# A change to a kernel

A Trainium2 kernel in raw Bass. Each change is traced through the code before it is run; then its result is given, and at the end why.

## The inputs

From the reference program:

~~~python
D_MODEL = 1024
BATCH = 1
SEQ = 256
DEPTH = 2
N_Q_HEADS = 16
N_KV_HEADS = 4
HEAD_DIM = D_MODEL // N_Q_HEADS
Q_PER_KV = N_Q_HEADS // N_KV_HEADS
WINDOW = 128
ATTN_BLOCK = 128
QKV_WIDTH = (N_Q_HEADS + 2 * N_KV_HEADS) * HEAD_DIM
N_BUCKETS = 32
MAX_DISTANCE = 128
SSM_EXPAND = 2
D_INNER = SSM_EXPAND * D_MODEL
SSM_HEAD_DIM = 64
N_SSM_HEADS = D_INNER // SSM_HEAD_DIM
N_SSM_GROUPS = 4
SSM_HEADS_PER_GROUP = N_SSM_HEADS // N_SSM_GROUPS
D_STATE = 128
CONV_WIDTH = 4
SSM_CHUNK = 128
D_XBC = D_INNER + 2 * N_SSM_GROUPS * D_STATE
D_IN_PROJ = D_INNER + D_XBC + N_SSM_HEADS
D_FF = 7 * D_MODEL // 2
N_EXPERTS = 8
TOP_K = 2
N_ATTN_LAYERS = (DEPTH + 1) // 2
N_SSM_LAYERS = DEPTH // 2
NORM_EPS = 1e-6
kernel_name = 'swa_sink_ssd_moe_hybrid'
_drawn_inputs = setup_inputs
def setup_inputs(seed: int = 0) -> dict:
    key = jax.random.key(seed)
    ks = jax.random.split(key, 24)
    f32 = jnp.float32
    nrm = lambda k, shape, sc: jax.random.normal(k, shape, f32) * sc
    na, nm = N_ATTN_LAYERS, N_SSM_LAYERS
    dt0 = jnp.exp(jax.random.uniform(ks[13], (nm, N_SSM_HEADS), f32)
                  * (math.log(0.1) - math.log(0.001)) + math.log(0.001))
    dt0 = jnp.maximum(dt0, 1e-4)
    return {
        'x': nrm(ks[0], (BATCH, SEQ, D_MODEL), 1.0),
        'c': nrm(ks[1], (BATCH, D_MODEL), 1.0),
        'ada_w': nrm(ks[2], (DEPTH, D_MODEL, 6 * D_MODEL), D_MODEL ** -0.5),
        'ada_b': nrm(ks[3], (DEPTH, 6 * D_MODEL), 0.02),
        'norm_gain': 1.0 + nrm(ks[4], (DEPTH, 2, D_MODEL), 0.1),
        'rel_bias': nrm(ks[5], (N_BUCKETS, N_Q_HEADS), 0.5),
        'attn_w_qkv': nrm(ks[6], (na, D_MODEL, QKV_WIDTH), D_MODEL ** -0.5),
        'attn_q_gain': 1.0 + nrm(ks[7], (na, HEAD_DIM), 0.1),
        'attn_k_gain': 1.0 + nrm(ks[8], (na, HEAD_DIM), 0.1),
        'attn_sinks': nrm(ks[9], (na, N_Q_HEADS), 0.5),
        'attn_w_o': nrm(ks[10], (na, N_Q_HEADS * HEAD_DIM, D_MODEL), (N_Q_HEADS * HEAD_DIM) ** -0.5),
        'ssm_w_in': nrm(ks[11], (nm, D_MODEL, D_IN_PROJ), D_MODEL ** -0.5),
        'ssm_conv_w': nrm(ks[12], (nm, CONV_WIDTH, D_XBC), CONV_WIDTH ** -0.5),
        'ssm_conv_b': nrm(ks[14], (nm, D_XBC), 0.02),
        'ssm_dt_bias': dt0 + jnp.log(-jnp.expm1(-dt0)),
        'ssm_a_log': jnp.log(jax.random.uniform(ks[15], (nm, N_SSM_HEADS), f32, 1.0, 16.0)),
        'ssm_d': 1.0 + nrm(ks[16], (nm, N_SSM_HEADS), 0.1),
        'ssm_norm_w': 1.0 + nrm(ks[17], (nm, D_INNER), 0.1),
        'ssm_w_out': nrm(ks[18], (nm, D_INNER, D_MODEL), D_INNER ** -0.5),
        'ffn_w_gu': nrm(ks[19], (na, D_MODEL, 2 * D_FF), D_MODEL ** -0.5),
        'ffn_w_down': nrm(ks[20], (na, D_FF, D_MODEL), D_FF ** -0.5),
        'moe_w_router': nrm(ks[21], (nm, D_MODEL, N_EXPERTS), D_MODEL ** -0.5),
        'moe_w_gu': nrm(ks[22], (nm, N_EXPERTS, D_MODEL, 2 * D_FF), D_MODEL ** -0.5),
        'moe_w_down': nrm(ks[23], (nm, N_EXPERTS, D_FF, D_MODEL), D_FF ** -0.5),
    }
def setup_inputs(seed=0):
    import zlib
    import numpy as np
    out = dict(_drawn_inputs(seed))
    spreads = {}
    factors = {'ssm_conv_b': 3.14, 'attn_sinks': 2.727}
    for name, (base, spread) in spreads.items():
        noise = np.random.default_rng([zlib.crc32(name.encode()), seed]).standard_normal(out[name].shape)
        drawn = base * np.exp(spread * noise) if base else spread * noise
        out[name] = jnp.asarray(drawn.astype(out[name].dtype))
    for name, factor in factors.items():
        out[name] = (out[name] * factor).astype(out[name].dtype)
    return out
~~~

## The kernel

This version passes the check below. Parts that the changes do not touch are left out, as marked.

~~~python
import math
import numpy as np
import concourse.bass as bass
from concourse import mybir
P = 128
D = 1024
SEQ = 256
T = SEQ // P
KD = D // P
HEADS, KV, HD = 16, 4, 64
GQ = HEADS // KV
QKV = (HEADS + 2 * KV) * HD
# ... lines 13 to 24 left out
HALF = 512
# ... lines 26 to 32 left out
EARLY = {"qkv": 3, "wo": 4, "ffn": 2, "proj": 3, "wout": 4}
# ... lines 34 to 38 left out
    if dist < exact:
        return dist
    return min(BUCKETS - 1, exact + int(math.log(dist / exact) / math.log(MAXDIST / exact) * (BUCKETS - exact)))
def shape_constants():
    i = np.arange(P)
    square = np.zeros((P, 6, P), np.float32)
    square[:, 5] = np.eye(P)[::-1]
    square[:, 0] = np.eye(P)
    square[:, 1] = 1
    square[:, 2] = i[:, None] <= i[None]
    square[:, 3] = i[:, None] < i[None]
    square[:, 4] = i[None]
    table = np.zeros((BUCKETS + 1, 3 * P), np.float32)
    for j in range(3 * P):
        dist = 2 * P - 1 - j
        table[bucket_of(dist) if 0 <= dist < WINDOW else BUCKETS, j] = 1
    return square.reshape(P, 6 * P), table
def build(nc, A, out, square_in, table_in, overflow_at=P, debug=None):
    f32, f32r, i32, u32 = mybir.dt.float32, mybir.dt.float32r, mybir.dt.int32, mybir.dt.uint32
    ACT = mybir.ActivationFunctionType
    ALU = mybir.AluOpType
    AX = mybir.AxisListType
    top = [(nc.sbuf_base + 31) // 32 * 32]
    def place(name, shape, dtype=f32, at=None):
        size = int(np.prod(shape[1:])) * 4
        if at is None:
            at = top[0]
            top[0] += (size + 31) // 32 * 32
        return nc.alloc_sbuf_tensor_at(name, shape, dtype, offset=at)
    def area(size):
        top[0] += size
        return top[0] - size
    raw = place("raw", [P, RAW, TW])
    w_hi = place("w_hi", [P, SPLIT, TW], f32r)
    w_lo = place("w_lo", [P, SPLIT, TW], f32r)
    x = place("x", [P, T, D])
    A_AT = area(2 * KD * SEQ * 4)
    U_AT = area(2 * FK * SEQ * 4)
    mod = place("mod", [P, 7, D])
    S_AT = area(2 * D * 4)
    square = place("square", [P, 5, P])
    F_AT = area(4096)
    bias_rows = place("bias_rows", [12, D])
    vecs = place("vecs", [P, P])
    cond = place("cond", [P, KD])
    cond_hi, cond_lo = (place(n, [P, KD], f32r) for n in ("cond_hi", "cond_lo"))
    ss, ms, rs = (place(n, [P, 2]) for n in ("ss", "ms", "rs"))
    flag = place("flag", [1, 1], i32)
    spare = place("spare", [P, 9])
    w_r = place("w_r", [P, KD, EXPERTS])
    comb = place("comb", [P, T, EXPERTS + 1])
    slot_of = place("slot_of", [P, T, EXPERTS + 1])
    assert top[0] <= nc.sbuf_usable_end, top[0]
    ident, ones, tri, tri_strict, column = (square[:, n, :] for n in range(5))
    rel_rows = place("rel_rows", [BUCKETS, HEADS], f32, A_AT + 512)
    vec_rows = place("vec_rows", [P, P], f32, A_AT)
    a_hi = place("a_hi", [P, KD, SEQ], f32r, A_AT)
    a_lo = place("a_lo", [P, KD, SEQ], f32r, A_AT + KD * SEQ * 4)
    ada = place("ada", [P, 2, D], f32, S_AT)
    hm = place("hm", [P, T, D], f32, S_AT)
    h_hi = place("h_hi", [P, FK, SEQ], f32r, U_AT)
    h_lo = place("h_lo", [P, FK, SEQ], f32r, U_AT + FK * SEQ * 4)
# ... lines 101 to 108 stand in the diff
    sc = place("sc", [P, 2, GQ * 2 * P], f32, U_AT + 40960)
    qk_square = place("qk_square", [P, T, HEADS * HD], f32, U_AT + 40960)
    p_t = [place("p_t0", [P, 1, GQ * P], f32, U_AT + 53248), place("p_t1", [P, 2, GQ * P], f32, U_AT + 49152)]
    k2 = place("k2", [P, T, KV, 2, HD], f32, U_AT + 53248)
    sinks = place("sinks", [P, HEADS], f32, F_AT)
    qk_gain = place("qk_gain", [P, 2, HD], f32, F_AT + 64)
    relb = place("relb", [BUCKETS + 1, HEADS], f32, F_AT + 576)
    table = place("table", [BUCKETS + 1, 3 * P], f32, F_AT + 640)
    reltab = place("reltab", [HEADS, 3 * P], f32, F_AT + 2176)
    NQK = HEADS + KV
    qk_ss = place("qk_ss", [P, T, NQK], f32, F_AT + 3712)
    stat = place("stat", [P, 2, 4, GQ], f32, F_AT + 3872)
    z_s = place("z_s", [P, T, DI], f32, U_AT)
    xbc = place("xbc", [P, T, XBC], f32, U_AT + 16384)
    b_t = place("b_t", [P, SG, SEQ], f32, U_AT + 40960)
    c_t = place("c_t", [P, SG, SEQ], f32, U_AT + 45056)
    u_pad = place("u_pad", [P, 2, 2, SEQ + TAPS], f32, S_AT)
    cv = place("cv", [P, 2, 2, SEQ], f32, U_AT + 49152)
    dec = place("dec", [P, 2, HG * P], f32, U_AT + 49152)
    xd = place("xd", [P, 2, HG * SHD], f32, A_AT)
    xde = place("xde", [P, 2, HG * SHD], f32, A_AT + 4096)
    y_tmp = place("y_tmp", [P, HG * SHD], f32, S_AT)
    y_sq = place("y_sq", [P, HG * SHD], f32, S_AT + 2048)
    state = place("state", [P, SG, HG * SHD], f32, A_AT + 8192)
    w_dt = place("w_dt", [P, KD, SH], f32, F_AT)
    w_dt_hi = place("w_dt_hi", [P, KD, SH], f32r, S_AT + 4160)
    w_dt_lo = place("w_dt_lo", [P, KD, SH], f32r, S_AT + 5184)
    srow = place("srow", [P, 3, SH], f32, F_AT + 1024)
    dt = place("dt", [P, T, SH], f32, F_AT + 1408)
    dt_a = place("dt_a", [P, T, SH], f32, F_AT + 1664)
    dt_e = place("dt_e", [P, T, SH], f32, F_AT + 1920)
    acs = place("acs", [P, 2 * T, SH], f32, F_AT + 2176)
    acs_e = place("acs_e", [P, T, SH], f32, F_AT + 2688)
    end_e = place("end_e", [P, T, SH], f32, F_AT + 2944)
    cbm = place("cbm", [P, P], f32, F_AT + 3200)
    yss = place("yss", [P, T, SG], f32, F_AT + 3712)
    y_hi = place("y_hi", [P, DI // P, SEQ], f32r, A_AT)
    y_lo = place("y_lo", [P, DI // P, SEQ], f32r, U_AT)
    EH = FK * P * 4
    e_hi = place("e_hi", [P, FK, P], f32r, U_AT)
    e_lo = place("e_lo", [P, FK, P], f32r, U_AT + EH)
    t_hi = place("t_hi", [P, T, D], f32r, U_AT + 2 * EH)
    t_lo = place("t_lo", [P, T, D], f32r, U_AT + 2 * EH + 8192)
    y_sum = place("y_sum", [P, T, D], f32, U_AT + 2 * EH + 16384)
    pick = place("pick", [P, T, P], f32r, U_AT + 2 * EH + 24576)
    put = place("put", [P, T, P], f32r, U_AT + 2 * EH + 25600)
    g_hi = place("g_hi", [P, KD, P], f32r, A_AT)
    g_lo = place("g_lo", [P, KD, P], f32r, A_AT + 4096)
    yd_hi = place("yd_hi", [P, D], f32r, A_AT + 8192)
    yd_lo = place("yd_lo", [P, D], f32r, A_AT + 12288)
    w_r_hi = place("w_r_hi", [P, KD, EXPERTS], f32r, F_AT + 2816)
    w_r_lo = place("w_r_lo", [P, KD, EXPERTS], f32r, F_AT + 3072)
    lg = place("lg", [P, T, EXPERTS], f32, F_AT + 2304)
    mx = place("mx", [P, T, 8], f32, F_AT + 2368)
    mi = place("mi", [P, T, 8], u32, F_AT + 2432)
    mif = place("mif", [P, T, 8], f32, F_AT + 2496)
    oh = place("oh", [P, T, 2, EXPERTS], f32, F_AT + 2560)
    tw = place("tw", [P, T, 3], f32, F_AT + 2688)
    msk = place("msk", [P, T, EXPERTS], f32, F_AT + 2720)
    cmax = place("cmax", [P, 1], f32, F_AT + 2784)
    acc = [nc.alloc_psum_tensor(f"acc{n}", [P, 2 * HALF], f32) for n in range(3)]
    xb = [nc.alloc_psum_tensor(f"xb{n}", [P, HALF], f32) for n in range(2)]
    rel_dram = nc.dram_tensor("rel_scratch", (HEADS, 3 * P), f32, kind="Internal").ap()
    def r32(ap):
        return ap.bitcast(f32)
    sem = nc.alloc_semaphore
    raw_ready = [sem(f"raw_ready{n}") for n in range(RAW)]
    raw_used = sem("raw_used")
    hi_ready = sem("hi_ready")
    w_used = sem("w_used")
    acc_full = sem("acc_full")
    acc_done = [sem(f"acc_done{n}") for n in range(3)]
    xb_full = sem("xb_full")
    xb_done = [sem(f"xb_done{n}") for n in range(2)]
# ... lines 183 to 190 stand in the diff
    ss_ready, ms_ready, root_ready, hm_ready, x_ready = (
        sem(n) for n in ("ss_ready", "ms_ready", "root_ready", "hm_ready", "x_ready"))
# ... lines 193 to 198 stand in the diff
        sem(n) for n in ("z_ready", "u_ready", "cv_ready", "cs_ready", "norm_free"))
    dtv_ready, dte_ready, dta_ready, acs_ready, acse_ready = (
        sem(n) for n in ("dtv_ready", "dte_ready", "dta_ready", "acs_ready", "acse_ready"))
    d_ready, e_ready, mt_ready, y_ready, yss_ready, yms_ready, yroot, yn_ready = (
        sem(n) for n in ("d_ready", "e_ready", "mt_ready", "y_ready", "yss_ready", "yms_ready",
                         "yroot", "yn_ready"))
    t_hi_ready, t_lo_ready, tw_in, tw_exp, mask_ready, route_ready = (
        sem(n) for n in ("t_hi_ready", "t_lo_ready", "tw_in", "tw_exp", "mask_ready", "route_ready"))
    pick_ready, put_ready, yd_hi_ready, yd_lo_ready, final_step = (
        sem(n) for n in ("pick_ready", "put_ready", "yd_hi_ready", "yd_lo_ready", "final_step"))
    def ada_before(s):
        return min(n_ada, s * n_ada // (BODY - KD))
    def ada_after(s):
        return ada_before(s + 1) != ada_before(s)
    n_ada = 6 * KD
    raw0, spl0, pc0, pr0 = {}, {}, {}, {}
    at = [0, 0, 0, 0]
    for stage, raws, splits, pieces, pairs in (
        ("start", 0, 0, 2, 0), ("ada", 2 * KD, 2 * KD, 0, 2), ("norm0", 0, 0, 4, 0),
        ("qkv", 12, 12, 0, 4), ("heads", 0, 0, 6 + 2, 0), ("attend", 4 * KD, 0, 20 + 6, 12),
        ("wo", KD, KD, 0, 2), ("norm1", 0, 0, 4, 0),
        ("ffn", BODY + n_ada, BODY, 2 * FJ + 12, 2 * FJ + 2), ("norm2", 0, 0, 4, 0),
        ("proj", 5 * KD, 5 * KD, 1 + 22 + 1, 10),
        ("ssd", 0, 0, 8, 16), ("ynorm", 0, 0, 8, 0), ("wout", 2 * KD, 2 * KD, 0, 2),
        ("norm3", 0, 0, 4, 0), ("route", 0, 0, 2, 0), ("moe", 0, 0, 0, 0),
    ):
        raw0[stage], spl0[stage], pc0[stage], pr0[stage] = at
        at = [a + b for a, b in zip(at, (raws, splits, pieces, pairs))]
    def body_pieces(mixture):
        after = {}
        for j in range(FJ):
            after.setdefault(KD * (j + 1) + 3, []).extend(("h", j, t) for t in range(1 if mixture else T))
        if mixture:
            for n in range(2 * T):
                after.setdefault(2 * KD + 4 + 2 * n, []).append(("scatter", n // 2, n % 2))
            after.setdefault(3 * KD + 4, []).append(("put",))
            for n in range(4):
                after.setdefault(FJ * KD + 8 + 4 * n, []).append(("gather", n // 2, n % 2))
        else:
            done = 0
            for s in range(BODY):
                if ada_after(s):
                    done += 1
                    if done % KD == 0:
                        c = done // KD - 1
                        after.setdefault(min(s + 1, BODY - 1), []).extend(("ada", c, n) for n in range(2))
        order, n = {}, 0
        for s in sorted(after):
            order[s] = [(n + m, *what) for m, what in enumerate(after[s])]
            n += len(after[s])
        return order
    PIECES = {False: body_pieces(False), True: body_pieces(True)}
    assert sum(len(v) for v in PIECES[True].values()) == 16
    assert sum(len(v) for v in PIECES[False].values()) == 2 * FJ + 12
    def pieces_read_after(mixture, s):
        last = s == BODY - 1
        found = list(PIECES[mixture].get(s - LEAD, []))
        if last:
            for later in range(s - LEAD + 1, BODY):
                found += PIECES[mixture].get(later, [])
        return found
    UNITS = [(g, b) for g in range(KV) for b in range(T)]
# ... lines 261 to 265 left out
    att_piece, out_piece, bias_piece, n = {}, {}, {0: pc0["heads"] + 6}, pc0["attend"]
    for u, (g, b) in enumerate(UNITS):
# ... lines 268 to 272 left out
        if u < KV - 1:
# ... lines 274 to 276 left out
    assert n + 1 == pc0["wo"]
    def turn_piece(t, part):
        return pc0["heads"] + (2 * T + t if part == 2 else 2 * t + part)
# ... lines 280 to 295 left out
    sums_piece = pc0["proj"] + 2
    cv_piece, n = {("f", 0): pc0["proj"] + 1}, pc0["proj"] + 3
# ... lines 298 to 300 left out
    assert n == pc0["ssd"]
# ... lines 302 to 304 left out
    class Body:
        def __init__(self, mixture, e=0, rnd=0):
            self.mixture, self.e = mixture, e
            self.tiles = 1 if mixture else T
            if mixture:
                self.raw = raw0["moe"] + rnd * EXPERTS * BODY
                self.spl = spl0["moe"] + rnd * EXPERTS * BODY
                self.pc = pc0["moe"] + rnd * ROUND_PIECES + 4
                self.pr = pr0["moe"] + rnd * EXPERTS * (FJ + 1)
                self.rnd = rnd
            else:
                self.raw, self.spl, self.pc, self.pr, self.rnd = raw0["ffn"], spl0["ffn"], pc0["ffn"], pr0["ffn"], 0
        def raw_no(self, s):
            extra = 0 if self.mixture else ada_before(s)
            return self.raw + s + extra
        def pair(self, j, t):
            if not self.mixture:
                n = self.pr + T * j + t
                return n % 3, n // 3
            q = 2 if j == FJ else j % 2
            used = pair_uses0[q] + self.rnd * EXPERTS * moe_uses[q] + (0 if j == FJ else j // 2)
            return q, used + self.e * moe_uses[q]
        def full(self, j):
            return self.spl + KD * (j + 1) + self.e * BODY
    def rep(e, per):
        return e * per
    def swiglu_source(w_gu, w_down, s):
        if s < FJ * KD:
            j, k = divmod(s, KD)
            return w_gu[k * P:(k + 1) * P, :].rearrange("p (h n) -> p h n", h=2)[:, :, j * HALF:(j + 1) * HALF]
        k = s - FJ * KD
        return w_down[k * P:(k + 1) * P, :]
    block = nc.Block()
    with block:
        @block.sync
        def _(sp):
            def load(no, src, e=0):
                if no >= RAW:
                    sp.wait_ge(raw_used, no - RAW + 1 + rep(e, BODY))
                dst = raw[:, no % RAW, :]
                if len(src.shape) == 3:
                    dst = dst.rearrange("p (h n) -> p h n", h=src.shape[1])
                sp.dma_start(dst, src).then_inc(raw_ready[no % RAW], 16)
            def row(src, n):
                return bass.AP(src.tensor, src.offset, [[0, P], [1, n]])
            sp.dma_start(square[:, :, :], square_in[:, 0:5 * P].rearrange("p (n m) -> p n m", n=5)).then_inc(ld_square, 16)
            sp.dma_start(reversal, square_in[:, 5 * P:6 * P]).then_inc(ld_square, 16)
            sp.dma_start(vec_rows[0:KD, :], A["c"].rearrange("b (k p) -> (b k) p", p=P)).then_inc(ld_vecs, 16)
            sp.dma_start(vec_rows[KD:KD + TAPS * CH, :], A["ssm_conv_w"][0].rearrange("t (k p) -> (t k) p", p=P)).then_inc(ld_vecs, 16)
            sp.dma_start(vec_rows[KD + TAPS * CH:P, :], A["ssm_conv_b"].rearrange("b (k p) -> (b k) p", p=P)).then_inc(ld_vecs, 16)
            sp.dma_start(table[:, :], table_in).then_inc(ld_tab, 16)
            sp.dma_start(rel_rows[:, :], A["rel_bias"]).then_inc(ld_tab, 16)
            sp.dma_start(bias_rows[:, :], A["ada_b"].rearrange("l (g n) -> (l g) n", n=D)).then_inc(ld_rows, 16)
            sp.dma_start(x[:, :, :], A["x"][0].rearrange("(t p) n -> p t n", p=P)).then_inc(ld_x, 16)
            sp.dma_start(w_r[:, :, :], A["moe_w_router"][0].rearrange("(k p) n -> p k n", p=P)).then_inc(ld_router, 16)
            sp.dma_start(sinks[:, :], row(A["attn_sinks"], HEADS)).then_inc(ld_att, 16)
            sp.dma_start(qk_gain[:, 0, :], row(A["attn_q_gain"], HD)).then_inc(ld_att, 16)
            sp.dma_start(qk_gain[:, 1, :], row(A["attn_k_gain"], HD)).then_inc(ld_att, 16)
            def ada_load(layer, no, i):
                c, k = divmod(i, KD)
                load(no, A["ada_w"][layer, k * P:(k + 1) * P, c * D:(c + 1) * D])
            no = 0
            for i in range(2 * KD):
                ada_load(0, no, i)
                no += 1
                if i == KD:
                    for half in range(2):
                        sp.dma_start(mod[:, 1 + 3 * half, :], row(A["norm_gain"][0, half:half + 1, :], D)).then_inc(ld_gain, 16)
                    sp.wait_ge(xb_done[1], 1)
                    sp.dma_start(rel_dram, reltab[:, :]).then_inc(st_rel, 16)
            w = A["attn_w_qkv"][0]
            for k in range(KD):
                load(no, w[k * P:(k + 1) * P, 0:D])
                no += 1
# ... lines 379 to 391 stand in the diff
                load(no, A["attn_w_o"][0, k * P:(k + 1) * P, :])
                no += 1
            if debug == "x0":
                sp.wait_ge(x_ready, T)
                sp.dma_start(out[0].rearrange("(t p) n -> p t n", p=P), x[:, :, :]).then_inc(st_out, 16)
                sp.wait_ge(st_out, 16)
                return
            n = 0
            for s in range(BODY):
                load(no, swiglu_source(A["ffn_w_gu"][0], A["ffn_w_down"][0], s))
                no += 1
                if s == RAW:
                    sp.wait_ge(hm_ready, 4 * T)
                    for c in range(6):
                        src = A["norm_gain"][1, c // 3:c // 3 + 1, :] if IS_SCALE[c] else A["ada_b"][1:2, c * D:(c + 1) * D]
                        sp.dma_start(mod[:, MOD_SLOT[1][c], :], row(src, D)).then_inc(ld_gain, 16)
                if ada_after(s):
                    ada_load(1, no, n)
                    n += 1
                    no += 1
            if debug == "x1":
                sp.wait_ge(x_ready, 2 * T)
                sp.dma_start(out[0].rearrange("(t p) n -> p t n", p=P), x[:, :, :]).then_inc(st_out, 16)
                sp.wait_ge(st_out, 16)
                return
            w = A["ssm_w_in"][0]
            for i in range(5 * KD):
                g, k = PROJ_GROUPS[i // KD], i % KD
                load(no, w[k * P:(k + 1) * P, g * TW:(g + 1) * TW])
                no += 1
                if i == KD - 1:
                    sp.wait_ge(x_ready, 2 * T)
                    sp.dma_start(w_dt[:, :, :], w[:, 5 * TW:NPROJ].rearrange("(k p) n -> p k n", p=P)).then_inc(ld_mix, 16)
                    for r, name in enumerate(("ssm_dt_bias", "ssm_a_log", "ssm_d")):
                        sp.dma_start(srow[:, r, :], row(A[name], SH)).then_inc(ld_mix, 16)
            sp.wait_ge(norm_free, 1)
            sp.dma_start(mod[:, 0:2, :], bass.AP(A["ssm_norm_w"].tensor, 0, [[0, P], [1, DI]])).then_inc(ld_norm, 16)
            for k in range(2 * KD):
                load(no, A["ssm_w_out"][0, k * P:(k + 1) * P, :])
                no += 1
            if debug == "x2":
                sp.wait_ge(x_ready, 3 * T)
                sp.dma_start(out[0].rearrange("(t p) n -> p t n", p=P), x[:, :, :]).then_inc(st_out, 16)
                sp.wait_ge(st_out, 16)
                return
            assert no == raw0["moe"]
            def experts(rnd):
                with sp.Fori(0, EXPERTS) as e:
                    for s in range(BODY):
                        load(raw0["moe"] + rnd * EXPERTS * BODY + s,
                             swiglu_source(A["moe_w_gu"][0, e], A["moe_w_down"][0, e], s), e)
            experts(0)
            sp.wait_ge(route_ready, 1)
            most = sp.value_load(flag[0:1, 0:1], min_val=0, max_val=SEQ)
            with sp.If(most > overflow_at):
                experts(1)
            sp.wait_ge(x_ready, 3 * T + 1)
            sp.dma_start(out[0].rearrange("(t p) n -> p t n", p=P), x[:, :, :]).then_inc(st_out, 16)
            sp.wait_ge(st_out, 16)
        @block.scalar
        def _(act):
            steps = [0]
            def own(ins):
# ... lines 455 to 469 left out
            def piece(c):
                act.wait_ge(xb_full, c + 1)
                return xb[c % 2]
            def gemm(stage, evacuate, groups, after=None):
# ... lines 474 to 479 left out
                for gi, n_tiles in enumerate(groups):
# ... lines 481 to 490 left out
            def norm_root(n):
                warm(ACT.Sqrt)
                if n == 0:
                    act.wait_ge(ld_x, 16)
# ... lines 495 to 500 left out
            def norm(n, stage):
                if n:
                    norm_root(n)
                for hf in range(2):
                    for t in range(T):
                        b = piece(pc0[stage] + T * hf + t)
# ... lines 507 to 524 left out
            early_hi("qkv")
            norm(0, "norm0")
            def qkv_out(g, pr):
                lo, n = (0, D) if g == 0 else (D, QKV - D)
                for t in range(T):
                    act.activation(qkv[:, t, lo:lo + n], acc[(pr + t) % 3][:, 0:n], ACT.Copy).then_inc(acc_done[(pr + t) % 3], 1)
            QK_PARTS = ((slice(0, HEADS), slice(0, D)), (slice(HEADS, NQK), slice(D, NQK * HD)))
            def qk_squares(part):
                for n in range(pr0["qkv"] + T * part, pr0["qkv"] + T * (part + 1)):
# ... lines 534 to 537 left out
                act.activation(qk_square[:, :, 0:cols.stop - cols.start], qkv[:, :, cols], ACT.Square).then_inc(qk_sq, 1)
# ... lines 539 to 547 left out
            gemm("qkv", qkv_out, (KD, KD // 2), qk_steps)
# ... lines 549 to 562 left out
            def exps(u):
# ... lines 564 to 566 left out
                for i in range(GQ):
# ... lines 568 to 582 left out
            for u in range(8):
# ... lines 584 to 588 left out
                if u < KV - 1:
# ... lines 590 to 597 left out
            def body(B):
                e = B.e
                for s in range(BODY):
# ... lines 601 to 610 left out
                    for c, kind, *which in pieces_read_after(B.mixture, s):
                        c += B.pc
                        if kind == "h":
                            act.wait_ge(xb_full, c + 1 + rep(e, 16))
# ... lines 615 to 617 left out
                        elif kind == "put":
                            act.wait_ge(xb_full, c + 1 + rep(e, 16))
                            act.activation(put[:, :, :], xb[c % 2][:, 0:T * P].rearrange("p (t m) -> p t m", t=T),
                                           ACT.Copy).then_inc(xb_done[c % 2], 1)
                        elif kind == "gather" and which[0] == 0:
                            act.wait_ge(xb_full, c + 1 + rep(e, 16))
# ... lines 624 to 639 left out
            def mixer_steps(i):
                if i == DT_AT - 1:
                    act.wait_ge(ld_mix, 64)
# ... lines 643 to 686 left out
            act.wait_ge(ld_router, 16)
            act.activation(w_r_hi[:, :, :], w_r[:, :, :], ACT.Copy).then_inc(small_hi, 1)
            early_hi("wout")
            def y_turned(q):
                for t in range(T):
                    b = piece(pc0["ynorm"] + T * q + t)
# ... lines 693 to 703 left out
            def first_gather(rnd):
                for q in range(2):
                    c = pc0["moe"] + rnd * ROUND_PIECES + q
# ... lines 707 to 720 left out
        def _(dve):
# ... lines 722 to 740 left out
            def ada_piece(c, n, pc):
                dve.wait_ge(xb_full, pc + 1)
# ... lines 743 to 759 left out
            def norm(n, stage):
# ... lines 761 to 770 left out
                def turned_lo(m):
                    hf, t = divmod(m, T)
                    part = (slice(None), slice(4 * hf, 4 * hf + 4), slice(t * P, (t + 1) * P))
                    piece_lo(pc0[stage] + m, (a_hi[part], a_lo[part]))
# ... lines 775 to 797 left out
            dve.wait_ge(ld_tab, 32)
# ... lines 799 to 825 left out
            early_lo("qkv")
# ... lines 827 to 829 left out
            qk_heads = qkv[:, :, 0:NQK * HD].rearrange("p t (h d) -> p t h d", d=HD)
# ... lines 831 to 840 left out
            def qk_steps(i):
# ... lines 842 to 844 left out
                if i == KD + 2:
                    dve.wait_ge(qk_root, 1)
                    qk_scale(slice(0, HEADS))
                    dve.wait_ge(ld_att, 48)
# ... lines 849 to 851 left out
            gemm("qkv", (KD, KD // 2), qk_steps)
# ... lines 853 to 856 left out
            for t in range(T):
                for twice in range(2):
                    dve.tensor_tensor(k2[:, t, :, twice, :], qk_heads[:, t, HEADS:NQK, :],
                                      qk_gain[:, 1:2, :].to_broadcast([P, KV, HD]), ALU.mult).then_inc(qk_ready, 1)
            def unit_scores(u):
# ... lines 862 to 868 left out
                s3 = sc[:, u % 2, 0:GQ * w].rearrange("p (i m) -> p i m", i=GQ)
                sink = sinks[:, GQ * g:GQ * (g + 1)].rearrange("p (i o) -> p o i", o=2)
                top_, exit_ = (stat[:, u % 2, q, :].rearrange("p (o i) -> p o i", o=2) for q in (0, 3))
                for o in range(2):
                    own(dve.scalar_tensor_tensor(s3[:, 2 * o:2 * o + 2, :],
                                                 acc[n % 3][:, o * HALF:o * HALF + 2 * w].rearrange("p (i m) -> p i m", i=2), HD ** -0.5,
                                                 bias[:, GQ * g + 2 * o:GQ * g + 2 * o + 2, (1 - blk) * P:2 * P], ALU.mult, ALU.add))
# ... lines 876 to 880 left out
            def unit_probs(u):
# ... lines 882 to 884 left out
                s3 = sc[:, u % 2, 0:GQ * w].rearrange("p (i m) -> p i m", i=GQ)
# ... lines 886 to 888 left out
                dve.tensor_tensor(s3, s3, total.unsqueeze(2).to_broadcast([P, GQ, w]), ALU.mult).then_inc(p_ready, 1)
# ... lines 890 to 898 left out
            for u in range(8):
                if u < 7:
                    if u:
                        dve.wait_ge(xb_full, att_piece[u - 1] + UNITS[u - 1][1] + 1)
# ... lines 903 to 921 left out
            def body(B):
                e = B.e
                ada_n = 0
                for s in range(BODY):
# ... lines 926 to 944 left out
                    for c, kind, *which in pieces_read_after(B.mixture, s):
# ... lines 946 to 957 left out
                        elif kind == "gather" and which[0] == 1:
                            dve.wait_ge(xb_full, c + 1 + rep(e, 16))
# ... lines 960 to 969 left out
            def build_pick(col, rnd):
                for t in range(T):
                    dve.tensor_scalar(pick[:, t, :], column, slot_of[:, t, bass.ds(col, 1)],
                                      None, ALU.is_equal).then_inc(pick_ready, 1)
            def scatter_sum(c, t, hf, col, e=0):
                dve.wait_ge(xb_full, c + 1 + rep(e, 16))
                dve.wait_ge(xb_done[c % 2], c // 2 + rep(e, 8))
                dst = y_sum[:, t, hf * HALF:(hf + 1) * HALF]
                dve.scalar_tensor_tensor(dst, xb[c % 2][:, :], comb[:, t, bass.ds(col, 1)], dst, ALU.mult, ALU.add).then_inc(xb_done[c % 2], 1)
# ... lines 979 to 988 left out
            def dt_sum():
                dve.wait_ge(ld_mix, 64)
                c = pc0["proj"]
                dve.wait_ge(xb_full, c + 1)
# ... lines 993 to 1001 left out
            def run_sums():
                c = sums_piece
                dve.wait_ge(xb_full, c + 1)
# ... lines 1005 to 1008 left out
            def convolve(q):
                c = cv_piece["f", q]
                dve.wait_ge(xb_done[c % 2], c // 2 + 1)
                if q >= 2:
                    dve.wait_ge(cs_ready, q - 1)
                    if q - 2 < 8:
                        dve.wait_ge(xb_full, cv_piece["b", q - 2] + 1)
# ... lines 1016 to 1050 left out
            for q in range(2):
                dve.wait_ge(xb_done[q], (pc0["ssd"] + 1 - q) // 2)
# ... lines 1053 to 1066 left out
            def unit_mid(u):
                c, g = SUNITS[u]
                pc = pc0["ssd"] + u
                dve.wait_ge(xb_full, pc + 1)
# ... lines 1071 to 1109 left out
            dve.wait_ge(ld_norm, 16)
# ... lines 1111 to 1117 left out
            def y_turned(q):
                for t in range(T):
                    part = (slice(None), slice(4 * q, 4 * q + 4), slice(t * P, (t + 1) * P))
                    piece_lo(pc0["ynorm"] + T * q + t, (y_hi[part], y_lo[part]))
# ... lines 1122 to 1133 left out
            dve.wait_ge(xb_full, pc0["route"] + 1)
            b = xb[pc0["route"] % 2]
            own(dve.tensor_copy(lg[:, :, :], b[:, 0:T * EXPERTS].rearrange("p (t m) -> p t m", t=T)))
            dve.sem_inc(xb_done[pc0["route"] % 2], 1)
# ... lines 1138 to 1158 left out
            c = pc0["route"] + 1
            dve.wait_ge(xb_full, c + 1)
# ... lines 1161 to 1169 left out
            def experts(rnd):
                if rnd:
                    for q in range(2):
                        dve.wait_ge(xb_done[q], (pc0["moe"] + ROUND_PIECES + 1 - q) // 2)
# ... lines 1174 to 1177 left out
                for q in range(2):
                    c = pc0["moe"] + rnd * ROUND_PIECES + 2 + q
                    dve.wait_ge(xb_full, c + 1)
# ... lines 1181 to 1185 left out
                for n in range(4):
                    scatter_sum(pc0["moe"] + rnd * ROUND_PIECES + 4 + 16 * EXPERTS + n, n // 2, n % 2, EXPERTS)
# ... lines 1188 to 1191 left out
            for q in range(2):
                dve.wait_ge(xb_done[q], (pc0["moe"] + ROUND_PIECES + 1 - q) // 2)
# ... lines 1194 to 1200 left out
        def _(pe):
# ... lines 1202 to 1209 left out
            def weight_tile(w, parts, pairs, lhs, tiles, first, last, e=0, no=0):
# ... lines 1211 to 1213 left out
                for t in range(tiles):
                    if first:
                        open_pair(*pairs[t])
                    for m, (k, to, col) in enumerate(parts):
# ... lines 1218 to 1222 left out
                for t in range(tiles):
                    for m, (k, to, col) in enumerate(parts):
# ... lines 1225 to 1228 left out
            def gemm(stage, groups, lhs, after=None, rows_of=None):
                i = 0
                for gi, tiles in enumerate(groups):
                    pr = pr0[stage] + T * gi
                    pairs = [((pr + t) % 3, (pr + t) // 3) for t in range(T)]
                    for n, parts in enumerate(tiles):
# ... lines 1235 to 1242 left out
            def turn(c, src, n):
                b = open_piece(c)
                for m in range(n):
                    mm = pe.transpose(b[:, m * P:(m + 1) * P], src(m), ident)
                mm.then_inc(xb_full, 1)
            def norm(n, stage):
                for hf in range(2):
                    for t in range(T):
                        m = T * hf + t
                        pe.wait_ge(hm_ready, 2 * T * n + m + 1)
                        turn(pc0[stage] + m, lambda m: hm[:, t, (4 * hf + m) * P:(4 * hf + m + 1) * P], 4)
                turned(stage, 0)
            def turned(stage, hf):
                for c in range(pc0[stage] + T * hf, pc0[stage] + T * (hf + 1)):
                    pe.wait_ge(xb_done[c % 2], c // 2 + 1)
            def pieces_on(q, c):
                return (c + 1 - q) // 2
            pe.wait_ge(ld_square, 32)
            pe.wait_ge(ld_vecs, 48)
            pe.transpose(xb[0][:, 0:P], vec_rows[:, :], ident).then_inc(xb_full, 1)
            pe.wait_ge(relb_set, 3)
            pe.wait_ge(ld_tab, 32)
            pe.matmul(xb[1][0:HEADS, 0:3 * P], relb[:, :], table[:, :], start=True, stop=True).then_inc(xb_full, 1)
            pe.wait_ge(ld_rows, 16)
            def one_ada(c, n, pc):
                b = open_piece(pc)
                cols = slice(n * HALF, (n + 1) * HALF)
                if IS_SCALE[c]:
                    pe.matmul(b[:, :], ident[0:12, 6 + c:7 + c].to_broadcast([12, P]), bias_rows[:, cols], start=True, stop=False)
                pe.matmul(b[:, :], ones, ada[:, c % 2, cols], start=not IS_SCALE[c], stop=True).then_inc(xb_full, 1)
                if n == 1:
                    pe.wait_ge(xb_full, pc + 1)
                    pe.sem_inc(ada_ready, 1)
            HALVES = (slice(0, HALF), slice(HALF, 2 * HALF))
            def ada_bias(c):
                pair = ada_pair(c)
                open_pair(pair % 3, pair // 3)
                for cols in HALVES:
                    pe.matmul(acc[pair % 3][:, cols], ident[0:12, c:c + 1].to_broadcast([12, P]), bias_rows[:, cols],
                              start=True, stop=False)
            def ada_sum(c):
                ada_bias(c)
                pe.wait_ge(raw_used, raw0["attend"] + (c - 1) * KD)
                for cols in HALVES:
                    mm = pe.matmul(acc[ada_pair(c) % 3][:, cols], ones, ada[:, c % 2, cols], start=False, stop=True)
                mm.then_inc(ada_ready, 1)
            def ada_tiles():
                for i in range(2 * KD):
                    c, k = divmod(i, KD)
                    no, w, pair = raw0["ada"] + i, spl0["ada"] + i, ada_pair(c)
                    if k == 0:
                        ada_bias(c)
                    pe.wait_ge(hi_ready, w + 1)
                    halves = [(acc[pair % 3][:, cols], w_hi[:, w % SPLIT, cols], w_lo[:, w % SPLIT, cols])
                              for cols in HALVES]
                    for part in (cond_hi, cond_lo):
                        for o, hi, lo in halves:
                            pe.matmul(o, part[:, k:k + 1].to_broadcast([P, P]), hi, start=False, stop=False)
                    pe.wait_ge(raw_used, no + 1)
                    for o, hi, lo in halves:
                        mm = pe.matmul(o, cond_hi[:, k:k + 1].to_broadcast([P, P]), lo, start=False, stop=k == KD - 1)
                    mm.then_inc(w_used, 1)
            pe.wait_ge(cond_ready, 3)
            ada_tiles()
# ... lines 1307 to 1315 stand in the diff
                for part in range(2):
                    turn(turn_piece(t, part), lambda m: qkv[:, t, (4 * part + m) * P:(4 * part + m + 1) * P], 4)
# ... lines 1318 to 1324 stand in the diff
            def scores(u):
                g, blk = UNITS[u]
                w = P * (blk + 1)
                n = score_pair(u)
                o = open_pair(n % 3, n // 3)
                for i in range(GQ):
                    hh = HD * (i % 2)
                    at_ = HALF * (i % 2) + w * (i // 2)
                    mm = pe.matmul(o[:, at_:at_ + w], q_t[hh:hh + HD, (GQ * g + i) // 2, blk * P:(blk + 1) * P],
                                   k_t[hh:hh + HD, g, 0:w], start=True, stop=True)
                mm.then_inc(acc_full, 1)
            def turn_probs(u):
                g, blk = UNITS[u]
                w = P * (blk + 1)
                pe.wait_ge(p_ready, u + 1)
                for kc in range(blk + 1):
                    turn(att_piece[u] + kc, lambda m: sc[:, u % 2, m * w + kc * P:m * w + (kc + 1) * P], GQ)
            def attend(u):
                g, blk = UNITS[u]
                for kc in range(blk + 1):
                    c = att_piece[u] + kc
                    pe.wait_ge(xb_done[c % 2], c // 2 + 1)
                o = open_piece(out_piece[u])
                for odd in range(2):
                    for kc in range(blk + 1):
                        probs = p_t[blk][:, kc, 2 * P * odd:2 * P * (odd + 1)].rearrange("p (i m) -> p i m", i=2)
                        mm = pe.matmul(o[HD * odd:HD * (odd + 1), 0:2 * P].rearrange("p (i m) -> p i m", i=2),
                                       qkv[:, kc, D + KV * HD + g * HD:D + KV * HD + (g + 1) * HD], probs,
                                       start=kc == 0, stop=kc == blk)
                mm.then_inc(xb_full, 1)
            scores(0)
            scores(1)
            for u in range(8):
                if u:
                    attend(u - 1)
                turn_probs(u)
                if u < 6:
                    scores(u + 2)
                if u < KV - 1:
                    bias_turn(u + 1)
                if u and u % 2 == 0:
                    ada_sum(1 + u // 2)
            attend(7)
            ada_sum(5)
            for q in range(2):
                pe.wait_ge(xb_done[q], pieces_on(q, pc0["wo"]))
            gemm("wo", [[wide(k) for k in range(KD)]], (a_hi, a_lo))
            if debug == "x0":
                return
            norm(1, "norm1")
            def body(B):
                e = B.e
                per = 16 if B.mixture else 0
                gu = (g_hi, g_lo) if B.mixture else (a_hi, a_lo)
                hid = (e_hi, e_lo) if B.mixture else (h_hi, h_lo)
                for s in range(BODY):
                    if s < FJ * KD:
                        j, k = divmod(s, KD)
                        first, last, lhs = k == 0, k == KD - 1, gu
                    else:
                        j, k = FJ, s - FJ * KD
                        first, last, lhs = k == 0, k == FK - 1, hid
# ... lines 1387 to 1401 left out
                    for c, kind, *which in PIECES[B.mixture].get(s, []):
                        c += B.pc
                        if kind == "h":
# ... lines 1405 to 1410 left out
                            mm.then_inc(xb_full, 1)
# ... lines 1412 to 1420 left out
                        elif kind == "put":
# ... lines 1422 to 1424 left out
                            mm.then_inc(xb_full, 1)
                        elif kind == "gather":
                            gather(c, which[0], which[1], e, per, B.rnd)
            def scatter(c, t, hf, e, per):
# ... lines 1429 to 1431 left out
                pe.matmul(b[:, :], put[:, t, :], yd_lo[:, cols], start=False, stop=True).then_inc(xb_full, 1)
            def gather(c, low, hf, e, per, rnd):
# ... lines 1434 to 1441 left out
                mm.then_inc(xb_full, 1)
# ... lines 1443 to 1460 left out
            def dt_product():
                pe.wait_ge(small_hi, 1)
                pe.wait_ge(small_lo, 1)
                b = open_piece(pc0["proj"])
                narrow(b, w_dt_hi, w_dt_lo, SH).then_inc(xb_full, 1)
            def run_sums():
# ... lines 1467 to 1470 left out
                mm.then_inc(xb_full, 1)
# ... lines 1472 to 1490 left out
            def unit_in(u):
# ... lines 1492 to 1498 left out
                pc = pc0["ssd"] + u
                b = open_piece(pc)
                pe.matmul(b[:, 0:P], b_t[:, g, c * P:(c + 1) * P], c_t[:, g, c * P:(c + 1) * P], start=True, stop=True).then_inc(xb_full, 1)
# ... lines 1502 to 1520 left out
            def y_turn(q):
                for t in range(T):
                    pe.wait_ge(yn_ready, T * q + t + 1)
                    turn(pc0["ynorm"] + T * q + t, lambda m: xbc[:, t, (4 * q + m) * P:(4 * q + m + 1) * P], 4)
            def y_stands(q):
                for c in range(pc0["ynorm"] + T * q, pc0["ynorm"] + T * (q + 1)):
# ... lines 1527 to 1541 left out
            b = open_piece(pc0["route"])
            narrow(b, w_r_hi, w_r_lo, EXPERTS).then_inc(xb_full, 1)
            pe.wait_ge(mask_ready, 1)
            b = open_piece(pc0["route"] + 1)
# ... lines 1546 to 1549 left out
            pe.matmul(b[:, 2 * EXPERTS:3 * EXPERTS], ones, msk[:, 1, :], start=False, stop=True).then_inc(xb_full, 1)
            def experts(rnd):
                pe.wait_ge(route_ready, rnd + 1)
                pe.wait_ge(t_lo_ready, T)
                for n in range(4):
                    gather(pc0["moe"] + rnd * ROUND_PIECES + n, n // 2, n % 2, 0, 0, rnd)
# ... lines 1556 to 1558 left out
                for n in range(4):
                    scatter(pc0["moe"] + rnd * ROUND_PIECES + 4 + 16 * EXPERTS + n, n // 2, n % 2, 0, 0)
# ... lines 1561 to 1579 left out
~~~

## The check

Each version is built for the chip and then run in the instruction-level simulator with its race detector on. The run must end, and the outputs must be finite and agree with the reference within bounds. A version can fail by a data race, a semaphore race, a deadlock, NaN or inf, wrong values, a read of memory that it has not written, or a refusal by the build. The simulator fills memory that was never written with NaN and refuses most reads of bytes that still belong to an earlier tile.

## Change 1, to the kernel above

~~~diff
--- before.py
+++ after.py
@@ -101,8 +101,8 @@
     h = place("h", [P, T, HALF], f32, F_AT)
     qkv = place("qkv", [P, T, QKV], f32, U_AT)
     bias = place("bias", [P, HEADS, 2 * P], f32, U_AT + 12288)
-    bias_rev = place("bias_rev", [P, KV, GQ, 2 * P], f32, A_AT)
-    BIAS_PLACE = (0, 2, 1, 3)
+    bias_rev = [place(f"bias_rev{g}", [P, GQ, 2 * P], f32, at_)
+                for g, at_ in enumerate((S_AT, S_AT + 4096, A_AT + 2048, A_AT + 10240))]
     reversal = mod[:, 6, 0:P]
     q_t = place("q_t", [P, KD, SEQ], f32, U_AT + 28672)
     k_t = place("k_t", [P, KV, SEQ], f32, U_AT + 36864)
@@ -183,8 +183,8 @@
     xb_hi = sem("xb_hi")
     dve_step = sem("dve_step")
     act_step = sem("act_step")
-    ld_square, ld_rows, ld_vecs, ld_x, ld_tab, ld_att, ld_bias, ld_mix, ld_norm, ld_router, st_rel, st_out = (
-        sem(n) for n in ("ld_square", "ld_rows", "ld_vecs", "ld_x", "ld_tab", "ld_att", "ld_bias", "ld_mix",
+    ld_square, ld_rows, ld_vecs, ld_x, ld_tab, ld_att, ld_mix, ld_norm, ld_router, st_rel, st_out = (
+        sem(n) for n in ("ld_square", "ld_rows", "ld_vecs", "ld_x", "ld_tab", "ld_att", "ld_mix",
                          "ld_norm", "ld_router", "st_rel", "st_out"))
     relb_set, cond_ready, ada_ready, ld_gain = (
         sem(n) for n in ("relb_set", "cond_ready", "ada_ready", "ld_gain"))
@@ -193,6 +193,7 @@
     qk_sq, qk_ms, qk_root, qk_ready, max_ready, exp_ready, p_ready = (
         sem(n) for n in ("qk_sq", "qk_ms", "qk_root", "qk_ready", "max_ready",
                          "exp_ready", "p_ready"))
+    ld_bias = [sem(f"ld_bias{n}") for n in range(2)]
     small_hi, small_lo = sem("small_hi"), sem("small_lo")
     gate_ready = sem("gate_ready")
     z_ready, u_ready, cv_ready, cs_ready, norm_free = (
@@ -379,13 +380,18 @@
             for k in range(0, KD, 2):
                 load(no, w[k * P:(k + 2) * P, D:QKV].rearrange("(h p) n -> p h n", h=2))
                 no += 1
+            def bias_load(g):
+                sp.dma_start(bias_rev[g][:, :, :],
+                             bass.AP(rel_dram.tensor, g * GQ * 3 * P, [[1, P], [3 * P, GQ], [1, 2 * P]])).then_inc(ld_bias[g // 2], 16)
+            sp.wait_ge(st_rel, 16)
+            sp.wait_ge(xb_full, pc0["qkv"])
+            for g in (0, 1):
+                bias_load(g)
             for i in range(2 * KD, 6 * KD):
                 if i == 2 * KD + RAW:
-                    sp.wait_ge(st_rel, 16)
                     sp.wait_ge(w_used, spl0["heads"])
-                    for g in range(KV):
-                        sp.dma_start(bias_rev[:, BIAS_PLACE[g], :, :],
-                                     bass.AP(rel_dram.tensor, g * GQ * 3 * P, [[1, P], [3 * P, GQ], [1, 2 * P]])).then_inc(ld_bias, 16)
+                    for g in (2, 3):
+                        bias_load(g)
                 ada_load(0, no, i)
                 no += 1
             for k in range(KD):
@@ -1307,9 +1313,11 @@
             norm(0, "norm0")
             gemm("qkv", [[wide(k) for k in range(KD)], [[(k, 0, 0), (k + 1, 0, HALF)] for k in range(0, KD, 2)]], (a_hi, a_lo), rows_of="norm0")
             def bias_turn(g):
+                if g == 2:
+                    pe.wait_ge(ld_bias[1], 16 * 2)
                 for m in range(2):
                     pe.matmul(open_piece(bias_piece[g] + m)[:, :], reversal,
-                              bias_rev[:, BIAS_PLACE[g], 2 * m:2 * m + 2, :].rearrange("p k m -> p (k m)"),
+                              bias_rev[g][:, 2 * m:2 * m + 2, :].rearrange("p k m -> p (k m)"),
                               start=True, stop=True).then_inc(xb_full, 1)
             for t in range(T):
                 pe.wait_ge(qk_ready, t + 1)
@@ -1318,7 +1326,7 @@
             for t in range(T):
                 pe.wait_ge(qk_ready, T + 2 * t + 2)
                 turn(turn_piece(t, 2), lambda m: k2[:, t, m].rearrange("p a d -> p (a d)"), 4)
-            pe.wait_ge(ld_bias, 16 * KV)
+            pe.wait_ge(ld_bias[0], 16 * 2)
             bias_turn(0)
             for q in range(2):
                 pe.wait_ge(xb_done[q], pieces_on(q, pc0["attend"]))
~~~

### Trace

1. The diff, hunk by hunk.
   - Hunk 1: `bias_rev` becomes four [P, 4, 256] f32 tensors at S_AT, S_AT+4096, A_AT+2048 and A_AT+10240. `BIAS_PLACE` goes.
   - Hunks 2 and 3: the single `ld_bias` becomes a list of two semaphores.
   - Hunk 4, SP: `bias_load(g)` increments `ld_bias[g // 2]`. Loads 0 and 1 issue after the qkv weight loads, behind waits on `st_rel` and `xb_full`. Loads 2 and 3 stay at i == 2*KD + RAW behind `w_used`.
   - Hunk 5, PE: `bias_turn` waits on `ld_bias[1]` at g == 2 and indexes `bias_rev[g]`.
   - Hunk 6, PE: `ld_bias[0]` >= 32 replaces `ld_bias` >= 64.

2. Sizes and shapes. Each tensor takes 4*256*4 = 4096 bytes per partition.
   - Tensors 0 and 1 fill S_AT..S_AT+8192, exactly `area(2 * D * 4)`.
   - Tensor 2 covers A_AT+2048..6144 and tensor 3 covers A_AT+10240..14336, inside the 16384 bytes of the A area.
   - No area grows.
   - The DMA source is [128, 4, 256], as is the destination. Its last element within a head row is 127+255 = 382, below 384.
   - The matmul's moving operand `bias_rev[g][:, 2*m:2*m+2, :]` is 512 contiguous f32 columns in SBUF, one PSUM bank of output. It is legal.

3. Does load 0 or 1 overwrite `hm` while it is still read? `hm` occupies the same 8192 bytes at S_AT.
   - Its printed readers in norm0 are the PE turns: four pieces, each `mm.then_inc(xb_full, 1)` on its last transpose.
   - Counts: start has 2 pieces, so pc0["norm0"] = 2 and pc0["qkv"] = 6. Start contributes 2 increments (vec_rows transpose, relb matmul) and norm0 four.
   - `sp.wait_ge(xb_full, pc0["qkv"])` is therefore met exactly when the fourth turn completes. The Trainium skill's TensorE page says matmuls complete in program order, and a transpose is one.
   - The last turn itself waited for `hm_ready` >= 4, so the producers of those values are ordered before the DMA too. ACT and DVE then take the pieces from xb. The wait on 6 closes the question.

4. Is the DRAM source written? `sp.dma_start(rel_dram, reltab[:, :]).then_inc(st_rel, 16)` is the one increment before it, and `sp.wait_ge(st_rel, 16)` now stands before all four loads. This is the full DMA count, so the data has landed. The removed wait at the later place is covered by the earlier one on the same queue.

5. Can SP now block something that it waits for?
   - At the new waits SP has issued 16 ada tiles and 12 qkv tiles, plus the norm gains. PE's norm0 turns need the modulation of chunks 0 and 1, `x` and the gains, all of them issued.
   - The following ada tiles i = 16.. belong to attend, and no norm0 work uses them.
   - The relb matmul and its evacuation come before the earlier `xb_done[1]` wait that SP has already passed. No cycle forms.

6. `ada` [P, 2, D] is also at S_AT: `ada[:, 0]` is `bias_rev[0]` and `ada[:, 1]` is `bias_rev[1]`. When is it written again?
   - The "ada" stage for c = 0, 1 goes through `w_hi`, `w_lo` and PSUM, and does not read `ada`.
   - Attend's 32 tiles are c = 2..5. `ada_sum(2)` comes at u = 2, `ada_sum(3)` at u = 4, `ada_sum(4)` at u = 6, `ada_sum(5)` last. That fits four tiles per unit: c = 2 during u = 0, 1 and c = 3 during u = 2, 3.
   - The lines that accumulate them are left out, so their exact place in the DVE stream is not visible.

7. c = 2 against `bias_turn(0)`.
   - The DVE loop at u waits on pieces of u-1, matching sc's reuse for unit u+1, so the scores of unit 0 belong before the loop.
   - Those scores read `bias[:, GQ*g ...]`, which exists only after `bias_turn(0)` produced its pieces and they were copied out.
   - A c = 2 accumulation inside the loop is therefore behind PE's read of `bias_rev[0]`. PE's read was in turn behind both first DMAs through `ld_bias[0]` >= 32. The dependence holds for the loop placement implied by the counts.

8. c = 3 against `bias_turn(1)`, the narrower one.
   - PE order: u = 0 gives `turn_probs(0)`, `scores(2)`, `bias_turn(1)`; u = 1 gives `attend(0)`, `turn_probs(1)`, `scores(3)`, `bias_turn(2)`.
   - DVE at u = 2 waits `xb_full` >= att_piece[1] + UNITS[1][1] + 1, that is, both pieces of `turn_probs(1)`, which PE issues after `bias_turn(1)`.
   - Even an earlier accumulation, after the scores of unit 2 = (1, 0), would be ordered, since those use group 1's bias. PE has finished with `bias_rev[1]` by then.

9. Loads 2 and 3 against `a_hi`/`a_lo` of qkv.
   - They wait for `w_used` >= spl0["heads"] = 16 + 12 = 28, the last qkv weight tile, so PE has finished reading the operands.
   - SP reaches i = 16+RAW after tile no = 28+RAW-1, whose load waits `raw_used` >= 28, met without any attend tile. PE's new wait in `bias_turn(2)` therefore cannot starve SP.

10. Loads 2 and 3 against attention output. Unit (g, b) yields four heads, rows k = 2g and 2g+1 of `a_hi`/`a_lo`, each row 1024 bytes.
   - g = 0 uses A_AT+0..2048 and +8192..10240. Neither touches tensors 2 or 3, so `attend(0)` at u = 1 and `attend(1)` at u = 2 are harmless even if the DMA is late.
   - g = 1 uses +2048..4096 and +10240..12288, overlapping both. Its first output is `attend(2)`, issued at u = 3. `bias_turn(3)` is issued at u = 2, and evacuation needs `xb_full` for out_piece[2], after it.
   - g = 2 uses +4096..6144 and +12288..14336, later still; g = 3 misses both tensors.
   - The evacuation lines are left out, but this layout is the one that wo's k rows demand.

11. Semaphore values. `ld_bias[0]` receives 16 from g = 0 and 16 from g = 1, waited at 32. `ld_bias[1]` receives 32 from g = 2 and 3, waited at 32. No partial count is used. `bias_turn(1)` follows `bias_turn(0)` and `bias_turn(3)` follows `bias_turn(2)` on the PE queue, so each is covered. SP's wait on `xb_full` adds a waiter, and the printed increments of it are all PE's, in piece order.

12. Piece counts are unchanged: heads 6 + 2, attend 20 + 6. `reversal` sits in `mod[:, 6]`, and its use keeps its place in PE order.

13. Weighing. No fault was found in the printed lines. The riskiest new access is the sharing of `bias_rev[0]` and `bias_rev[1]` with `ada` and `hm`. The `hm` side is closed by `sp.wait_ge(xb_full, pc0["qkv"])`. The `ada` side rests on the scores' need for the bias and on DVE's `xb_full` wait at each u, with the accumulation lines unseen. The version is expected to pass, and a race there is the remaining possibility.

Verdict before the run: it passes the check (chance of passing: 86 in 100).

### Result

The version passed the check.

## Why change 1 passed

A near version failed with a semaphore race:

~~~text
SemaphoreRace: PE (I-7021) waits for semaphore $131 ld_bias >= 32, which can be met by SP (I-210) (incremented it to 16), SP (I-211) (incremented it to 32) and also by SP (I-237) (incremented it to 48), SP (I-238) (incremented it to 64): on hardware the wait may pass after either.
~~~

From that version to this one:

~~~diff
--- before.py
+++ after.py
@@ -184,6 +184,6 @@
     dve_step = sem("dve_step")
     act_step = sem("act_step")
-    ld_square, ld_rows, ld_vecs, ld_x, ld_tab, ld_att, ld_bias, ld_mix, ld_norm, ld_router, st_rel, st_out = (
-        sem(n) for n in ("ld_square", "ld_rows", "ld_vecs", "ld_x", "ld_tab", "ld_att", "ld_bias", "ld_mix",
+    ld_square, ld_rows, ld_vecs, ld_x, ld_tab, ld_att, ld_mix, ld_norm, ld_router, st_rel, st_out = (
+        sem(n) for n in ("ld_square", "ld_rows", "ld_vecs", "ld_x", "ld_tab", "ld_att", "ld_mix",
                          "ld_norm", "ld_router", "st_rel", "st_out"))
     relb_set, cond_ready, ada_ready, ld_gain = (
@@ -194,4 +194,5 @@
         sem(n) for n in ("qk_sq", "qk_ms", "qk_root", "qk_ready", "max_ready",
                          "exp_ready", "p_ready"))
+    ld_bias = [sem(f"ld_bias{n}") for n in range(2)]
     small_hi, small_lo = sem("small_hi"), sem("small_lo")
     gate_ready = sem("gate_ready")
@@ -382,5 +383,5 @@
             def bias_load(g):
                 sp.dma_start(bias_rev[g][:, :, :],
-                             bass.AP(rel_dram.tensor, g * GQ * 3 * P, [[1, P], [3 * P, GQ], [1, 2 * P]])).then_inc(ld_bias, 16)
+                             bass.AP(rel_dram.tensor, g * GQ * 3 * P, [[1, P], [3 * P, GQ], [1, 2 * P]])).then_inc(ld_bias[g // 2], 16)
             sp.wait_ge(st_rel, 16)
             sp.wait_ge(xb_full, pc0["qkv"])
@@ -1314,5 +1315,5 @@
             def bias_turn(g):
                 if g == 2:
-                    pe.wait_ge(ld_bias, 16 * KV)
+                    pe.wait_ge(ld_bias[1], 16 * 2)
                 for m in range(2):
                     pe.matmul(open_piece(bias_piece[g] + m)[:, :], reversal,
@@ -1326,5 +1327,5 @@
                 pe.wait_ge(qk_ready, T + 2 * t + 2)
                 turn(turn_piece(t, 2), lambda m: k2[:, t, m].rearrange("p a d -> p (a d)"), 4)
-            pe.wait_ge(ld_bias, 16 * 2)
+            pe.wait_ge(ld_bias[0], 16 * 2)
             bias_turn(0)
             for q in range(2):
~~~

The easiest place to break was PE's early wait before `bias_turn(0)`. It must prove that loads 0 and 1 have landed, while SP may already issue loads 2 and 3: their guard, `sp.wait_ge(w_used, spl0["heads"])`, asks for 28 weight tiles and is ordered neither after PE's bias wait nor after the completion of loads 0 and 1.

In the near version all four DMAs increment one `ld_bias`, and PE waits for 32. The message says that I-210 and I-211 (16, 32) or I-237 and I-238 (48, 64) can meet that wait. On the chip a full 16 per DMA is a sum over engines. The Trainium skill's DMA page says that DMAs in flight on one semaphore can fill each other's count.

Here `.then_inc(ld_bias[g // 2], 16)` splits them. `pe.wait_ge(ld_bias[0], 16 * 2)` can be met only by both early loads. `pe.wait_ge(ld_bias[1], 16 * 2)` covers loads 2 and 3 before `bias_turn(2)`. Each threshold is the whole total of its semaphore.

The memory moves hold as well. `sp.wait_ge(xb_full, pc0["qkv"])` is 6, the fourth norm0 turn, so `hm` has been read before S_AT is overwritten. The `w_used` wait protects `a_hi` and `a_lo`.

The trace in hindsight. The forecast was right. Step 11 decided it: 16 + 16 on each semaphore, each waited at 32, with no partial count. Steps 3, 9 and 10 close the `hm`, qkv-operand and attention-output overlaps; the numbers 6, 28 and the A_AT byte ranges recount correctly. Steps 6 to 8 rest on left-out DVE accumulation lines, and step 10 on left-out evacuation lines; steps 6 and 10 say so, step 7 says that its placement is implied by the counts, and step 8 leaves it unsaid, though step 13 names the lines as unseen. The pass settles both doubts for the checker. Step 11 does not spell out that loads 2 and 3 can be in flight together with loads 0 and 1 at PE's first wait, which is the reason for two semaphores.

To carry over. When one batch of DMAs is split into an early and a late group, check that a wait for the early group's count cannot be filled by late DMAs already in flight; a semaphore per group, waited at its full total, closes this.
